# A change to a kernel

A Trainium2 kernel in raw Bass. Each change is traced through the code before it is run; then its result is given, and at the end why.

## The inputs

From the reference program:

~~~python
D_MODEL = 1024
BATCH = 1
SEQ = 256
DEPTH = 2
EPS = 1e-6
MIX_W = 512
N_BRANCH = 4
A_HEADS = 4
A_V_DIM = MIX_W // A_HEADS
A_QK_DIM = A_V_DIM // 2
ATTN_Q_BLOCK = 128
B_HEADS = 4
B_HEAD_DIM = MIX_W // B_HEADS
MOBA_BLOCK = 256
MOBA_TOPK = 3
MOBA_Q_CHUNK = 16
C_WIDTH = MIX_W
C_GROUPS = 8
C_GROUP_DIM = C_WIDTH // C_GROUPS
C_CONV = 4
LRU_C = 8.0
D_HEADS = 4
D_HEAD_DIM = MIX_W // D_HEADS
D_CONV = 4
DELTA_CHUNK = 64
IN_SIZES = (MIX_W, MIX_W, MIX_W,
            MIX_W, MIX_W, MIX_W,
            C_WIDTH, C_WIDTH,
            MIX_W, MIX_W, MIX_W, MIX_W,
            D_HEADS, D_HEADS)
IN_COLS = sum(IN_SIZES)
FFN_DENSE = 2816
N_EXPERTS = 8
TOP_K = 2
FFN_EXPERT = 3584
N_DENSE = (DEPTH + 1) // 2
N_MOE = DEPTH // 2
kernel_name = "hybrid_gated_parallel_mixers_moe"
~~~

The reference program's inputs, by name, type and shape:

~~~text
x: float32 [1, 256, 1024]
norm_mix: float32 [2, 1024]
norm_ffn: float32 [2, 1024]
norm_final: float32 [1024]
w_in: float32 [2, 1024, 6152]
lam_q1: float32 [2, 64]
lam_k1: float32 [2, 64]
lam_q2: float32 [2, 64]
lam_k2: float32 [2, 64]
a_subln: float32 [2, 128]
c_conv_w: float32 [2, 4, 512]
c_conv_b: float32 [2, 512]
c_w_a: float32 [2, 8, 64, 64]
c_b_a: float32 [2, 8, 64]
c_w_x: float32 [2, 8, 64, 64]
c_b_x: float32 [2, 8, 64]
c_lambda: float32 [2, 512]
d_conv_w: float32 [2, 4, 1536]
d_A_log: float32 [2, 4]
d_dt_bias: float32 [2, 4]
d_norm: float32 [2, 128]
w_gate: float32 [2, 1024, 4, 1024]
b_gate: float32 [2, 4, 1024]
w_branch: float32 [2, 4, 512, 1024]
w_out: float32 [2, 1024, 1024]
ffn_w1: float32 [1, 1024, 2816]
ffn_w3: float32 [1, 1024, 2816]
ffn_w2: float32 [1, 2816, 1024]
router: float32 [1, 1024, 8]
moe_w1: float32 [1, 8, 1024, 3584]
moe_w3: float32 [1, 8, 1024, 3584]
moe_w2: float32 [1, 8, 3584, 1024]
~~~

## The kernel

This version passes the check below. Parts that the changes do not touch are left out, as marked.

~~~python
import math
from contextlib import ExitStack
import concourse.bass as bass
from concourse import mybir
F32 = mybir.dt.float32
F32R = mybir.dt.float32r
I32 = mybir.dt.int32
ALU = mybir.AluOpType
ACT = mybir.ActivationFunctionType
AX = mybir.AxisListType.X
P = 128
LAYERS, SEQ, DM = 2, 256, 1024
TT = SEQ // P
KD = DM // P
MIX = 512
# ... lines 16 to 19 left out
UC = 256
UNIT = KD * UC
MIX_SLOTS, FFN_SLOTS = 2, 6
NEG = -1.0e30
LRU_C = 8.0
EXPERTS, TOP_K = 8, 2
FFN, FFE = 2816, 3584
CHUNK = UC
DENSE_CHUNKS, MOE_CHUNKS = FFN // CHUNK, FFE // CHUNK
OVERFLOWS = (TOP_K * SEQ) // (P + 1)
PASSES = EXPERTS + OVERFLOWS
# ... lines 31 to 36 left out
C_IDENT, C_ONES, C_TRI, C_TRIX, C_CAUSAL, C_NEGT = 0, 128, 256, 384, 512, 768
# ... lines 38 to 41 left out
C_COLS = C_HALF + 32
# ... lines 43 to 52 left out
class Order:
    def __init__(self, eng, own):
        self.eng, self.own, self.count, self.open = eng, own, {}, []
    def run(self, ins, sem=None):
        sem = self.own if sem is None else sem
        ins.then_inc(sem, 1)
        self.count[sem.name] = self.count.get(sem.name, 0) + 1
        if sem not in self.open:
            self.open.append(sem)
    def settle(self):
        for sem in self.open:
            self.eng.wait_ge(sem, self.count[sem.name])
        self.open = []
    def step(self, ins, sem=None):
        self.run(ins, sem)
        self.settle()
def mixer_schedule():
# ... lines 70 to 93 left out
    out += chain + attn + [("stage", 0)]
    for j in range(BRANCHES * 4):
        out.append(("branch", j))
        if j % 4 == 0 and j < 12:
# ... lines 98 to 107 stand in the diff
    return last
def hybrid_trunk(nc, x, consts, params, cdiag, mix_units, dense_units, moe_units, norm_final, out):
    with ExitStack() as ctx:
        def sb(name, shape, dt=F32):
            return ctx.enter_context(nc.sbuf_tensor(name, shape, dt))
# ... lines 113 to 117 left out
        con = sb("con", [P, C_COLS])
        par = sb("par", [P, P_COLS])
        h = sb("h", [P, TT, DM])
        raw = [sb(f"raw{i}", [P, UNIT])[:, :] for i in range(MIX_SLOTS)]
        w_hi = [sb(f"w_hi{i}", [P, UNIT])[:, :].bitcast(F32R) for i in range(2)]
# ... lines 123 to 128 stand in the diff
        work_c = sb("work_c", [P, 6, NB, SEQ])
        work_d = sb("work_d", [P, 12 * (SEQ + 3)])
        work_e = sb("work_e", [P, 3, NB * SEQ])
        dcv = sb("dcv", [P, 12, SEQ])
        zt = sb("zt", [P, TT, MIX])
        dexp = sb("dexp", [P, TT, HEADS, P])
        sm = sb("sm", [P, 2, 2, SEQ])
        wT = sb("wT", [P, 2, SEQ])
        def in_gates(b0, b1):
            return gates[:, b0:b1, :].rearrange("p k t -> p (k t)")
        xs = in_gates(0, 8).rearrange("p (a d) -> p a d", a=TT)
# ... lines 140 to 142 left out
        cpad = in_gates(24, 29)[:, 0:NB * (SEQ + 3)].rearrange("p (b t) -> p b t", b=NB)
        dtmp, dusel = (in_gates(b, b + 4).rearrange("p (t h d) -> p t h d", t=TT, h=HEADS) for b in (24, 28))
        ot = zt[:, :, :].rearrange("p t (h d) -> p t h d", h=HEADS)
        banks_all = ctx.enter_context(nc.psum_tensor("banks_all", [P, 8, 512], F32))
        psum = [banks_all[:, i, :] for i in range(8)]
        ident = con[:, C_IDENT:C_IDENT + P]
        ones = con[:, C_ONES:C_ONES + P]
        tri = con[:, C_TRI:C_TRI + P]
        trix = con[:, C_TRIX:C_TRIX + P]
# ... lines 152 to 162 left out
        def heads_of(view):
            return view.rearrange("p (t h d) -> p t h d", t=TT, h=HEADS)
# ... lines 165 to 174 left out
        oT = [view.rearrange("p (b t) -> p b t", b=NB) if view is not None else oT_c[:, :, :]
              for view in (work_e[:, 0, :], work_e[:, 1, :], None, work_e[:, 2, :])]
        staged = [(x_hi[:, 0:NB, :], x_lo[:, 0:NB, :]),
                  tuple(v.rearrange("p (b t) -> p b t", b=NB) for v in (st_hi, st_lo))]
        ffn_raw = raw + [work_c[:, 2 * i:2 * i + 2, :, :].rearrange("p a b t -> p (a b t)") for i in range(3)]
        ffn_raw += [dcv[:, 0:8, :].rearrange("p b t -> p (b t)")]
# ... lines 181 to 186 stand in the diff
        xsel = in_gates(16, 20).rearrange("p (k s) -> p k s", k=KD)
        yexp = in_gates(20, 24)
        at = [0]
        def cols(n):
# ... lines 191 to 203 left out
        def cols2(n):
            at2[0] += n
            return work_d[:, at2[0] - n:at2[0]]
        lg, eq, one1, one2, pick, gsel, member, vslot = (cols2(16) for _ in range(8))
# ... lines 208 to 216 stand in the diff
            sp_arg sp_exp c_conv_ready c_gates_psum c_tanh c_a_t c_coef c_sqrt c_gelu_arg c_gelu_tanh
            ba_psum ba_cols ba_act dg_ready
            d_conv_ready d_tanh_ready d_silu_ready d_tok_psum d_tok_ready d_ss_ready d_rs_ready
            d_unit_ready d_back_psum d_T_ready d_cum_psum d_gcum_ready d_args_ready d_exp_ready d_ub_ready
            d_kk_psum d_u_ready d_xy_init dusel_ready inv_p_psum inv_p_ready inv_x_psum xy_ready
            r0_ready v0_psum v0_ready s_psum s_ready ks_psum ks_taken r1_ready v1_psum v1_ready
            o_psum o_ss_ready o_rs_ready z_tanh d_out_ready d_oT_psum
            at_s_psum at_s_taken at_max_ready at_exp_ready at_w_ready at_t_psum at_t_ready at_o_psum
# ... lines 225 to 230 stand in the diff
        for name in names.split():
            S[name] = sem(name)
        slot_loaded = [sem(f"slot_loaded{i}") for i in range(FFN_SLOTS)]
        def clear_semaphores():
            nums = sorted(s.num for s in sem_list)
            assert nums == list(range(nums[0], nums[-1] + 1))
            with nc.Block() as block:
                @block.sync
                def _(sp):
                    sp.sem_clear(range(nums[0], nums[-1] + 1))
        with nc.Block() as block:
            @block.sync
            def _(sp):
                sp.dma_start(con[:, :], consts).then_inc(S["in_loaded"], 16)
                sp.dma_start(h[:, :, :], x.rearrange("(t p) d -> p t d", p=P)).then_inc(S["in_loaded"], 16)
                sp.wait_ge(S["in_loaded"], 32)
        clear_semaphores()
        def norm_act(act, o):
            for t in range(TT):
                o.run(act.activation(in_gates(8, 12), h[:, t, :], ACT.Square,
                                     scale=DM ** -0.5, accum_out=ss[:, t:t + 1]), S["sumsq_ready"])
                o.settle()
        def pool_rsqrt(pool, o, n, scale, eps, ready):
# ... lines 254 to 279 left out
        def norm_split_act(act, o):
            for t in range(TT):
                for q in range(2):
                    act.wait_ge(S["xraw_ready"], 2 * t + q + 1)
                    cut = (slice(None), slice(4 * q, 4 * q + 4), slice(t * P, (t + 1) * P))
                    o.run(act.activation(x_hi[cut], xraw[cut], ACT.Copy), S["x_hi_ready"])
        def norm_split_dve(dve, o):
            for t in range(TT):
                for q in range(2):
                    dve.wait_ge(S["x_hi_ready"], 2 * t + q + 1)
                    dve.wait_ge(S["xraw_ready"], 2 * t + q + 1)
                    cut = (slice(None), slice(4 * q, 4 * q + 4), slice(t * P, (t + 1) * P))
                    o.run(dve.tensor_tensor(x_lo[cut], xraw[cut], x_hi[cut].bitcast(F32), ALU.subtract),
                          S["x_lo_ready"])
        def softplus_dve(dve, o, n, sem_arg, sem_exp, count):
# ... lines 295 to 297 left out
            dve.wait_ge(sem_exp, count)
# ... lines 299 to 313 left out
        def mixer_block(layer):
            with nc.Block() as block:
                @block.sync
                def _(sp):
# ... lines 318 to 321 left out
                    for u in range(MIX_UNITS):
                        if u >= MIX_SLOTS:
                            sp.wait_ge(S["unit_lo"], 2 * (u - MIX_SLOTS) + 2)
                        sp.dma_start(raw[u % MIX_SLOTS],
                                     mix_units[bass.ds(layer, 1), u, :, :].rearrange("l p c -> p (l c)")
                                     ).then_inc(slot_loaded[u % MIX_SLOTS], 16)
                @block.tensor
                def _(pe):
                    def unit(u, k):
                        return [w[u % 2].rearrange("p (k c) -> p k c", k=k) for w in (w_hi, w_lo)]
                    def proj(j):
# ... lines 333 to 339 left out
                        if U_Z <= u < U_A or u in (16, 17, 22, 23):
                            def operands(a, b, k):
                                return x[b][:, k, f * P:(f + 1) * P], w[a][:, k, :]
                        else:
                            def operands(a, b, k):
# ... lines 345 to 563 left out
                def _(act):
# ... lines 565 to 567 left out
                    def split_hi(half):
                        u, f = divmod(half, 2)
                        if u < MIX_UNITS:
                            if u >= 2:
                                act.wait_ge(S["unit_done"], u - 1)
                            act.wait_ge(slot_loaded[u % MIX_SLOTS], 16 * (u // MIX_SLOTS + 1))
                            cut = (slice(None), slice(f * UNIT // 2, (f + 1) * UNIT // 2))
                            copy(w_hi[u % 2][cut], raw[u % MIX_SLOTS][cut], S["unit_hi"])
# ... lines 576 to 587 left out
                    def proj(j):
# ... lines 589 to 614 left out
                        else:
                            for f in range(2):
                                b = 2 * (u - U_GATE) + f
                                ins = act.activation(gates[:, b, :], bank[:, f, :], ACT.Tanh,
# ... lines 619 to 653 left out
                    def d_tok(part):
                        if part == 0:
                            d_tanh(2)
                        for n in ((0, 1, 2, 3), (4, 5))[part]:
# ... lines 658 to 660 left out
                            copy((qtok, ktok, vtok)[g][:, t], hb(psum[3 + n % 5]), S["d_tok_ready"],
                                 scale=0.5 if g == 2 else 1.0)
# ... lines 663 to 774 left out
                def _(dve):
                    o = Order(dve, S["dve_own"])
                    TMPD = dtmp
                    def split_lo(half):
                        u, f = divmod(half, 2)
                        if u < MIX_UNITS:
                            dve.wait_ge(S["unit_hi"], half + 1)
                            cut = (slice(None), slice(f * UNIT // 2, (f + 1) * UNIT // 2))
                            o.run(dve.tensor_tensor(w_lo[u % 2][cut], raw[u % MIX_SLOTS][cut],
                                                    w_hi[u % 2][cut].bitcast(F32),
                                                    ALU.subtract), S["unit_lo"])
# ... lines 786 to 813 left out
                    def conv(dst, src, w, n0, n1, bias, ready):
                        for tap in range(TAPS):
                            for b in range(n0, n1):
                                col = w[:, b * TAPS + tap:b * TAPS + tap + 1]
                                if tap == 0 and bias is None:
                                    ins = dve.tensor_scalar(dst[:, b, :], src[:, b, 0:SEQ], col, None, ALU.mult)
                                elif tap == 0:
                                    ins = dve.tensor_scalar(dst[:, b, :], src[:, b, 0:SEQ], col, bias[:, b:b + 1],
                                                            ALU.mult, ALU.add)
                                else:
                                    ins = dve.scalar_tensor_tensor(dst[:, b, :], src[:, b, tap:tap + SEQ], col,
# ... lines 825 to 976 left out
                    def at_s(i):
# ... lines 978 to 988 left out
                        scale = (64 if b == 0 else P) ** -0.5
# ... lines 990 to 1013 left out
                    def at_oT(b):
# ... lines 1015 to 1026 left out
                        else:
                            o.settle()
                            dve.sem_inc(S["a_out_ready"], 1)
# ... lines 1030 to 1082 left out
        AHEAD = 2
        def over_chunks(eng, n, step):
            with eng.Fori(0, n // 2) as j:
                step(2 * j, 0, j)
                step(2 * j + 1, 1, j)
            if n % 2:
                step(n - 1, 0, n // 2)
        def load_chunk(sp, source, base, base_half):
            def step(c, half, j):
                sp.wait_ge(S["h13_psum"], base + c + 1)
                for i in range(2):
                    sp.dma_start(ffn_raw[3 * half + i], source(3 * c + i)).then_inc(slot_loaded[3 * half + i], 16)
                sp.wait_ge(S["w2_used"], base + c + 1)
                sp.dma_start(ffn_raw[3 * half + 2], source(3 * c + 2)).then_inc(slot_loaded[3 * half + 2], 16)
            return step
        def pe_chunks(pe, n, base, base_half, xT, width, product):
            def up(c, half, j):
                pe.wait_ge(S["f_hT_ready"], base + c + 1)
                for i in range(2):
                    pe.wait_ge(slot_loaded[3 * half + i], (base_half + j + 1) * 16)
                    w = ffn_raw[3 * half + i].rearrange("p (k c) -> p k c", k=KD)
                    for f in range(2):
                        for k in range(KD):
                            last = pe.matmul(psum[2 * half + i][:, f * width:(f + 1) * width],
                                             w[:, k, f * P:(f + 1) * P], xT[:, k, :], start=(k == 0),
                                             stop=(k == KD - 1))
                last.then_inc(S["h13_psum"], 1)
            def down(c, half, j, first=False, final=False):
                pe.wait_ge(S["f_hT_ready"], base + c + AHEAD + 1)
                pe.wait_ge(slot_loaded[3 * half + 2], (base_half + j + 1) * 16)
                w = ffn_raw[3 * half + 2].rearrange("p (f c) -> p f c", f=2)
                for f in range(2):
                    last = product(hT[half][:, f * width:(f + 1) * width], w[:, f, :], first and f == 0,
                                   final and f == 1)
                last.then_inc(S["w2_used"], 1)
            up(0, 0, 0)
            up(1, 1, 0)
            down(0, 0, 0, first=True)
            with pe.Fori(0, (n - 2) // 2) as j:
                up(2 * j + 2, 0, j + 1)
                down(2 * j + 1, 1, j)
                up(2 * j + 3, 1, j + 1)
                down(2 * j + 2, 0, j + 1)
            if n % 2:
                up(n - 1, 0, n // 2)
                down(n - 2, 1, n // 2 - 1)
                down(n - 1, 0, n // 2, final=True)
            else:
                down(n - 1, 1, n // 2 - 1, final=True)
        def act_chunk(act, base, width):
            def step(c, half, j):
                act.wait_ge(S["h13_psum"], base + c + AHEAD + 1)
                act.wait_ge(S["f_hT_ready"], base + c + 1)
                act.activation(fth[half][:, 0:2 * width], psum[2 * half][:, 0:2 * width], ACT.Tanh,
                               scale=0.5).then_inc(S["f_tanh"], 1)
            return step
        def dve_chunk(dve, base, width):
            def step(c, half, j):
                n = 2 * width
                dve.wait_ge(S["f_tanh"], base + c + 1)
                dve.scalar_tensor_tensor(fs[half][:, 0:n], fth[half][:, 0:n], 1.0, psum[2 * half][:, 0:n],
                                         ALU.add, ALU.mult).then_inc(S["f_h_ready"], 1)
                dve.wait_ge(S["w2_used"], base + c + 1)
                dve.wait_ge(S["f_h_ready"], base + c + 1)
                dve.tensor_tensor(hT[half][:, 0:n], fs[half][:, 0:n], psum[2 * half + 1][:, 0:n],
                                  ALU.mult).then_inc(S["f_hT_ready"], 1)
            return step
        def dense_block():
            with nc.Block() as block:
                @block.sync
                def _(sp):
                    over_chunks(sp, DENSE_CHUNKS, load_chunk(
                        sp, lambda u: dense_units[bass.ds(u, 1), :, :].rearrange("l p c -> p (l c)"), 0, 0))
                    sp.wait_ge(S["w2_used"], DENSE_CHUNKS + AHEAD)
                @block.tensor
                def _(pe):
                    pe.sem_inc(S["h13_psum"], AHEAD)
                    pe.sem_inc(S["w2_used"], AHEAD)
                    norm_pe(pe)
                    pe.wait_ge(S["xraw_ready"], 4)
                    def product(lhsT, w, first, final):
                        for t in range(TT):
                            for n in range(2):
                                last = pe.matmul(psum[4 + 2 * t + n][:, :], lhsT[:, t * P:(t + 1) * P],
                                                 w[:, n * 512:(n + 1) * 512], start=first, stop=final)
                        return last
                    pe_chunks(pe, DENSE_CHUNKS, 0, 0, xraw, SEQ, product)
                @block.scalar
                def _(act):
                    norm_act(act, Order(act, S["act_own"]))
                    over_chunks(act, DENSE_CHUNKS, act_chunk(act, 0, SEQ))
# ... lines 1174 to 1177 left out
                def _(dve):
                    o = Order(dve, S["dve_own"])
                    dve.sem_inc(S["f_hT_ready"], AHEAD)
                    norm_dve(dve, o, par_of("norm_ffn"))
                    over_chunks(dve, DENSE_CHUNKS, dve_chunk(dve, 0, SEQ))
                    dve.wait_ge(S["w2_used"], DENSE_CHUNKS + AHEAD)
                    for t in range(TT):
                        for n in range(2):
                            v = h[:, t, n * 512:(n + 1) * 512]
# ... lines 1187 to 1210 stand in the diff
                    for t in range(TT):
                        for k in range(KD):
                            last = pe.matmul(psum[0][:, 8 * t:8 * t + 8], xraw[:, k, t * P:(t + 1) * P], r[:, k, :],
                                             start=(k == 0), stop=(k == KD - 1))
                    last.then_inc(S["rt_psum"], 1)
                    pe.wait_ge(S["rt_member"], 1)
                    m = member.rearrange("p (t e) -> p t e", t=TT)
                    pe.matmul(psum[1][:, 0:8], trix, m[:, 0, :], start=True, stop=True)
                    pe.matmul(psum[1][:, 8:16], ones, m[:, 0, :], start=True, stop=False)
                    pe.matmul(psum[1][:, 8:16], trix, m[:, 1, :], start=False, stop=True)
# ... lines 1221 to 1284 stand in the diff
                    erev = con[:, C_EREV:C_EREV + EXPERTS]
                    def te(c):
                        return c.rearrange("p (t e) -> p t e", t=TT)
                    def each_t(row):
                        return row.unsqueeze(1).to_broadcast([P, TT, EXPERTS])
                    def each_e(c):
                        return c.unsqueeze(2).to_broadcast([P, TT, EXPERTS])
                    def best(src, value, chosen):
                        o.step(dve.tensor_reduce(value, te(src), AX, ALU.max))
                        o.step(dve.tensor_tensor(te(eq), te(src), each_e(value), ALU.is_equal))
                        o.step(dve.tensor_tensor(te(eq), te(eq), each_t(erev), ALU.mult))
                        o.step(dve.tensor_reduce(fi, te(eq), AX, ALU.max))
                        o.step(dve.tensor_tensor(te(chosen), each_t(erev), each_e(fi), ALU.is_equal))
# ... lines 1298 to 1303 left out
                    o.step(dve.tensor_tensor(dm, m1, m0, ALU.subtract), S["rt_arg"])
# ... lines 1305 to 1314 left out
                    o.step(dve.tensor_scalar(over, psum[1][:, 16:24], float(P), None, ALU.is_gt))
                    o.step(dve.memset(onesE, 1.0))
                    o.step(dve.tensor_tensor_scan(incl, onesE, over, 0.0, ALU.mult, ALU.add))
                    o.step(dve.tensor_tensor(pos, incl, over, ALU.subtract))
                    so = slot_of.rearrange("p (t q) -> p t q", t=TT)
                    go = gate_of.rearrange("p (t q) -> p t q", t=TT)
# ... lines 1321 to 1327 stand in the diff
                        o.step(dve.scalar_tensor_tensor(sq, pos, float(q), over, ALU.is_equal, ALU.mult))
                        o.step(dve.tensor_tensor(tmp8, sq, eidx, ALU.mult))
                        o.step(dve.tensor_reduce(table[:, EXPERTS + q:EXPERTS + q + 1], tmp8, AX, ALU.add))
                        for src, dst, shift in ((vslot, so, -float(P)), (gsel, go, 0.0)):
                            o.step(dve.tensor_tensor(te(pick), te(src), each_t(sq), ALU.mult))
                            o.step(dve.tensor_reduce(fi, te(pick), AX, ALU.add))
# ... lines 1334 to 1366 stand in the diff
            with nc.If(layer < 1):
                dense_block()
            with nc.Else():
                moe_block()
            clear_semaphores()
        with nc.Block() as block:
            gain_row = raw[0][:, 0:DM]
            @block.sync
            def _(sp):
                sp.dma_start(gain_row, norm_final).then_inc(S["in_loaded"], 16)
                for t in range(TT):
                    sp.wait_ge(S["xs_ready"], t + 1)
                    sp.dma_start(out[t * P:(t + 1) * P, :], xs[:, t, :]).then_inc(S["out_stored"], 16)
                sp.wait_ge(S["out_stored"], TT * 16)
# ... lines 1381 to 1477 left out
~~~

## The check

Each version is built for the chip and then run in the instruction-level simulator with its race detector on. The run must end, and the outputs must be finite and agree with the reference within bounds. A version can fail by a data race, a semaphore race, a deadlock, NaN or inf, wrong values, a read of memory that it has not written, or a refusal by the build. The simulator fills memory that was never written with NaN and refuses most reads of bytes that still belong to an earlier tile.

## Change 1, to the kernel above

~~~diff
--- before.py
+++ after.py
@@ -98,10 +98,10 @@
             out.append(("stage", j // 4 + 1))
     out += [("out", j) for j in range(DM // UC)]
     return out
-def product3(pe, out, operands, n, hi_ready=None, lo_ready=None, count=0):
+def product3(pe, out, operands, n, hi_ready=None, lo_ready=None, count=None):
     for i, (a, b) in enumerate(((0, 0), (0, 1), (1, 0))):
         for k in range(n):
-            if k % (n // 2) == 0 and b == 0 and count:
+            if k % (n // 2) == 0 and b == 0 and count is not None:
                 pe.wait_ge(lo_ready if a else hi_ready, count + k // (n // 2))
             lhsT, rhs = operands(a, b, k)
             last = pe.matmul(out, lhsT, rhs, start=(i == 0 and k == 0), stop=(i == 2 and k == n - 1))
@@ -123,6 +123,8 @@
         w_lo = [sb(f"w_lo{i}", [P, UNIT])[:, :].bitcast(F32R) for i in range(2)]
         x_hi, x_lo = (sb(n, [P, KD, SEQ])[:, :, :].bitcast(F32R) for n in ("x_hi", "x_lo"))
         st_hi, st_lo = (sb(n, [P, 4 * SEQ])[:, :].bitcast(F32R) for n in ("st_hi", "st_lo"))
+        ht_hi, ht_lo = ([v[:, i * CHUNK:(i + 1) * CHUNK].bitcast(F32R) for i in range(2)]
+                        for v in (sb("ht_hi", [P, 2 * CHUNK]), sb("ht_lo", [P, 2 * CHUNK])))
         small = sb("small", [P, 512])
         gates = sb("gates", [P, BRANCHES * KD, SEQ])
         oT_c = sb("oT_c", [P, NB, SEQ])
@@ -181,6 +183,10 @@
         hT = [dexp[:, :, :, :].rearrange("p t h d -> p (t h d)")[:, i * 512:(i + 1) * 512] for i in range(2)]
         fth = [in_gates(28, 32)[:, i * 512:(i + 1) * 512] for i in range(2)]
         fs = [in_gates(24, 28)[:, i * 512:(i + 1) * 512] for i in range(2)]
+        hf = [zt[:, i, 0:CHUNK] for i in range(2)]
+        w_parts = [(w_hi[0], w_lo[0]), (w_hi[1], w_lo[1]),
+                   tuple(v.rearrange("p k t -> p (k t)") for v in (x_hi, x_lo))]
+        xsel_hi, xsel_lo = (v.rearrange("p (k s) -> p k s", k=KD) for v in (st_hi, st_lo))
         sel = sm[:, 0, :, 0:P]
         selg = sm[:, 1, :, 0:P]
         selgT = wT[:, 0, :]
@@ -208,9 +214,9 @@
         m0, m1, dm, em, p0, p1, fi = (cols2(2) for _ in range(7))
         cnt, over, pos, incl, tmp8, onesE = (cols2(EXPERTS) for _ in range(6))
         selq = cols2(OVERFLOWS * EXPERTS)
-        slot_of, gate_of = cols2(TT * PASSES), cols2(TT * PASSES)
-        table = cols2(PASSES + 1)
-        table_i = sb("table_i", [P, PASSES + 1], I32)
+        slot_of, gate_of = cols2(TT * (PASSES + 1)), cols2(TT * (PASSES + 1))
+        table = cols2(PASSES + 2)
+        table_i = sb("table_i", [P, PASSES + 2], I32)
         names = """in_loaded small_loaded act_own dve_own pool_own
             sumsq_ready rstd_ready xs_ready xT_psum xraw_ready x_hi_ready x_lo_ready
             unit_hi unit_lo unit_done proj_evac st_hi_ready st_lo_ready acc_hi_ready acc_lo_ready
@@ -225,6 +231,8 @@
             at_o_taken a_ss_ready a_rs_ready a_out_ready at_oT_psum lam_arg lam_exp
             c_out_ready oA_ready oB_ready oD_ready br_psum br_taken acc_ready out_psum
             h13_psum f_tanh f_h_ready f_hT_ready y_psum w13_used w2_used f_out_taken
+            h1_psum h3_psum hT_psum f_s_ready f_hi_ready f_lo_ready
+            loads_over w1_hi w1_lo w3_hi w3_lo w2_hi w2_lo xsel_ready xsel_hi_ready xsel_lo_ready
             rt_psum rt_arg rt_exp rt_member rank_psum table_ready
             sel_ready gather_psum gather_ready selT_psum selT_ready y_ready scat_psum scat_taken out_stored"""
         S = {}
@@ -1187,24 +1195,42 @@
                             o.run(dve.scalar_tensor_tensor(v, psum[4 + 2 * t + n][:, :], 0.5, v, ALU.mult, ALU.add))
                     o.settle()
         def moe_block():
-            n_passes = PASSES
+            n = MOE_CHUNKS
+            kinds = ("w1", "w3", "w2")
+            def half_of(view, f):
+                return view[:, f * UNIT // 2:(f + 1) * UNIT // 2]
             with nc.Block() as block:
                 @block.sync
                 def _(sp):
+                    def load(row, i, slot):
+                        sp.dma_start(ffn_raw[2 * i + slot], moe_units[row, :, :].rearrange("l p c -> p (l c)")
+                                     ).then_inc(slot_loaded[2 * i + slot], 16)
+                    def load_chunk_of(expert, c, q, slot):
+                        for i, kind in enumerate(kinds):
+                            sp.wait_ge(S[kind + "_lo"], 2 * q - 2)
+                            load(bass.ds((expert * n + c) * 3 + i, 1), i, slot)
+                    for c in range(2):
+                        for i in range(3):
+                            load(slice(3 * c + i, 3 * c + i + 1), i, c)
                     sp.wait_ge(S["table_ready"], 1)
-                    total = sp.value_load(table_i[0:1, PASSES:PASSES + 1], min_val=EXPERTS, max_val=PASSES)
-                    with sp.Fori(0, n_passes) as p:
+                    total = sp.value_load(table_i[0:1, PASSES + 1:PASSES + 2], min_val=EXPERTS, max_val=PASSES)
+                    with sp.Fori(0, PASSES) as p:
                         expert = sp.value_load(table_i[0:1, bass.ds(p, 1)], min_val=0, max_val=EXPERTS - 1)
+                        after = sp.value_load(table_i[0:1, bass.ds(p + 1, 1)], min_val=0, max_val=EXPERTS - 1)
                         with sp.If(p < total):
-                            over_chunks(sp, MOE_CHUNKS, load_chunk(
-                                sp, lambda u: moe_units[bass.ds(expert * (3 * MOE_CHUNKS) + u, 1), :, :]
-                                .rearrange("l p c -> p (l c)"), p * MOE_CHUNKS, p * (MOE_CHUNKS // 2)))
+                            with sp.Fori(0, (n - 2) // 2) as j:
+                                for k in range(2):
+                                    load_chunk_of(expert, 2 * j + 2 + k, p * n + 2 * j + 2 + k, k)
+                            for k in range(2):
+                                load_chunk_of(after, k, p * n + n + k, k)
                         with sp.Else():
                             sp.nop()
+                    for slot in slot_loaded:
+                        sp.wait_ge(slot, total * (n // 2 * 16) + 16)
+                    sp.sem_inc(S["loads_over"], 1)
                 @block.tensor
                 def _(pe):
-                    pe.sem_inc(S["h13_psum"], AHEAD)
-                    pe.sem_inc(S["w2_used"], AHEAD)
+                    pe.sem_inc(S["w2_used"], 1)
                     norm_pe(pe)
                     pe.wait_ge(S["xraw_ready"], 4)
                     r = par_of("router").rearrange("p (k e) -> p k e", k=KD)
@@ -1221,64 +1247,159 @@
                     pe.matmul(psum[1][:, 16:24], ones, m[:, 0, :], start=True, stop=False)
                     pe.matmul(psum[1][:, 16:24], ones, m[:, 1, :], start=False, stop=True).then_inc(S["rank_psum"], 1)
                     pe.wait_ge(S["table_ready"], 1)
-                    total = pe.value_load(table_i[0:1, PASSES:PASSES + 1], min_val=EXPERTS, max_val=PASSES)
-                    with pe.Fori(0, n_passes) as p:
+                    total = pe.value_load(table_i[0:1, PASSES + 1:PASSES + 2], min_val=EXPERTS, max_val=PASSES)
+                    def gather(p):
+                        for k in range(KD):
+                            for t in range(TT):
+                                last = pe.matmul(psum[6 + k // 4][:, (k % 4) * P:(k % 4 + 1) * P],
+                                                 xs[:, t, k * P:(k + 1) * P], sel[:, t, :], start=(t == 0),
+                                                 stop=(t == TT - 1))
+                        last.then_inc(S["gather_psum"], 1)
+                    def scatter(t, p):
+                        pe.wait_ge(S["y_ready"], p * 2 + 2)
+                        pe.wait_ge(S["selT_ready"], p + 1)
+                        pe.wait_ge(S["scat_taken"], p * 4 + 2 * t + 2)
+                        for m in range(2):
+                            last = pe.matmul(psum[6 + m][:, :], selgT[:, t * P:(t + 1) * P],
+                                             yexp[:, m * 512:(m + 1) * 512], start=True, stop=True)
+                        last.then_inc(S["scat_psum"], 1)
+                    def up(i, par_, q):
+                        w = [v.rearrange("p (k c) -> p k c", k=KD) for v in w_parts[i]]
+                        x = (xsel_hi, xsel_lo)
+                        product3(pe, psum[par_ if i == 0 else 2][:, 0:CHUNK],
+                                 lambda a, b, k: (x[b][:, k, :], w[a][:, k, :]), KD,
+                                 S[kinds[i] + "_hi"], S[kinds[i] + "_lo"], q * 2 + 1
+                                 ).then_inc(S[("h1_psum", "h3_psum")[i]], 1)
+                    def turn(par_, q):
+                        pe.wait_ge(S["f_h_ready"], q + 1)
+                        for f in range(2):
+                            last = pe.transpose(psum[3][:, f * P:(f + 1) * P], hf[par_][:, f * P:(f + 1) * P],
+                                                ident)
+                        last.then_inc(S["hT_psum"], 1)
+                    def down(par_, q, first=False, final=False):
+                        w = [v.rearrange("p (f c) -> p f c", f=2) for v in w_parts[2]]
+                        x = (ht_hi[par_], ht_lo[par_])
+                        pe.wait_ge(S["f_lo_ready"], q + 1)
+                        for i, (a, b) in enumerate(((0, 0), (0, 1), (1, 0))):
+                            for f in range(2):
+                                if b == 0:
+                                    pe.wait_ge(S["w2_lo" if a else "w2_hi"], q * 2 + f + 1)
+                                for m in range(2):
+                                    last = pe.matmul(psum[4 + m][:, :], x[b][:, f * P:(f + 1) * P],
+                                                     w[a][:, f, m * 512:(m + 1) * 512],
+                                                     start=first and i == 0 and f == 0, stop=final and i == 2 and f == 1)
+                        last.then_inc(S["w2_used"], 1)
+                    def step(par_, q):
+                        up(0, par_, q)
+                        turn(1 - par_, q - 1)
+                        up(1, par_, q)
+                        down(1 - par_, q - 1)
+                    pe.wait_ge(S["sel_ready"], 1)
+                    gather(0)
+                    with pe.Fori(0, PASSES) as p:
                         with pe.If(p < total):
-                            pe.wait_ge(S["sel_ready"], p + 1)
-                            pe.wait_ge(S["scat_taken"], p * 4 + 4)
-                            for k in range(KD):
-                                for t in range(TT):
-                                    last = pe.matmul(psum[6 + k // 4][:, (k % 4) * P:(k % 4 + 1) * P],
-                                                     xs[:, t, k * P:(k + 1) * P], sel[:, t, :], start=(t == 0),
-                                                     stop=(t == TT - 1))
-                            last.then_inc(S["gather_psum"], 1)
+                            q0 = p * n
+                            pe.wait_ge(S["xsel_lo_ready"], p * 2 + 2)
+                            up(0, 0, q0)
+                            scatter(0, p)
+                            up(1, 0, q0)
+                            scatter(1, p)
+                            up(0, 1, q0 + 1)
+                            turn(0, q0)
+                            pe.wait_ge(S["scat_taken"], p * 4 + 6)
                             for t in range(TT):
-                                last = pe.transpose(psum[4][:, t * P:(t + 1) * P], selg[:, t, :], ident)
+                                last = pe.transpose(psum[6][:, t * P:(t + 1) * P], selg[:, t, :], ident)
                             last.then_inc(S["selT_psum"], 1)
-                            pe.wait_ge(S["gather_ready"], p * 2 + 2)
-                            pe.wait_ge(S["selT_ready"], p + 1)
-                            def product(lhsT, w, first, final):
-                                for n in range(2):
-                                    last = pe.matmul(psum[4 + n][:, :], lhsT, w[:, n * 512:(n + 1) * 512],
-                                                     start=first, stop=final)
-                                return last
-                            pe_chunks(pe, MOE_CHUNKS, p * MOE_CHUNKS, p * (MOE_CHUNKS // 2), xsel, P, product)
-                            pe.wait_ge(S["y_ready"], p * 2 + 2)
-                            for t in range(TT):
-                                if t == 1:
-                                    pe.wait_ge(S["scat_taken"], p * 4 + 6)
-                                for n in range(2):
-                                    last = pe.matmul(psum[6 + n][:, :], selgT[:, t * P:(t + 1) * P],
-                                                     yexp[:, n * 512:(n + 1) * 512], start=True, stop=True)
-                                last.then_inc(S["scat_psum"], 1)
+                            up(1, 1, q0 + 1)
+                            down(0, q0, first=True)
+                            with pe.Fori(0, (n - 2) // 2) as j:
+                                for k in range(2):
+                                    step(k, q0 + 2 * j + 2 + k)
+                            pe.wait_ge(S["sel_ready"], p + 2)
+                            pe.wait_ge(S["selT_ready"], p + 2)
+                            gather(p + 1)
+                            turn(1, q0 + n - 1)
+                            down(1, q0 + n - 1, final=True)
                         with pe.Else():
                             pe.nop()
+                    for t in range(TT):
+                        scatter(t, total)
                 @block.scalar
                 def _(act):
                     norm_act(act, Order(act, S["act_own"]))
+                    def split_hi(i, q, slot, loads):
+                        act.wait_ge(slot_loaded[2 * i + slot], loads * 16)
+                        for f in range(2):
+                            act.activation(half_of(w_parts[i][0], f), half_of(ffn_raw[2 * i + slot], f),
+                                           ACT.Copy).then_inc(S[kinds[i] + "_hi"], 1)
+                    for i in range(2):
+                        split_hi(i, 0, 0, 1)
+                    for m in range(2):
+                        act.activation(yexp[:, m * 512:(m + 1) * 512], con[:, 0:512], ACT.Copy,
+                                       scale=0.0).then_inc(S["y_ready"], 1)
+                    act.activation(selgT, con[:, 0:SEQ], ACT.Copy, scale=0.0).then_inc(S["selT_ready"], 1)
                     act.wait_ge(S["rt_arg"], 1)
                     act.activation(em, dm, ACT.Exp).then_inc(S["rt_exp"], 1)
                     act.wait_ge(S["table_ready"], 1)
-                    total = act.value_load(table_i[0:1, PASSES:PASSES + 1], min_val=EXPERTS, max_val=PASSES)
-                    with act.Fori(0, n_passes) as p:
+                    total = act.value_load(table_i[0:1, PASSES + 1:PASSES + 2], min_val=EXPERTS, max_val=PASSES)
+                    def xsel_split(p):
+                        for m in range(2):
+                            act.wait_ge(S["xsel_ready"], p * 2 + m + 1)
+                            act.activation(xsel_hi[:, 4 * m:4 * m + 4, :], xsel[:, 4 * m:4 * m + 4, :],
+                                           ACT.Copy).then_inc(S["xsel_hi_ready"], 1)
+                    def hidden_hi(par_, q):
+                        act.wait_ge(S["hT_psum"], q + 1)
+                        act.activation(ht_hi[par_], psum[3][:, 0:CHUNK], ACT.Copy).then_inc(S["f_hi_ready"], 1)
+                    def step(par_, q, pairs, first=False, p=None):
+                        act.wait_ge(S["h1_psum"], q + 1)
+                        act.activation(fth[par_][:, 0:CHUNK], psum[par_][:, 0:CHUNK], ACT.Tanh,
+                                       scale=0.5).then_inc(S["f_tanh"], 1)
+                        if not first:
+                            hidden_hi(1 - par_, q - 1)
+                        split_hi(0, q + 1, 1 - par_, pairs + 1 + par_)
+                        act.wait_ge(S["h3_psum"], q + 1)
+                        split_hi(1, q + 1, 1 - par_, pairs + 1 + par_)
+                        act.wait_ge(S["w2_used"], q + 1)
+                        split_hi(2, q, par_, pairs + 1)
+                    xsel_split(0)
+                    with act.Fori(0, PASSES) as p:
                         with act.If(p < total):
+                            q0, pairs = p * n, p * (n // 2)
+                            step(0, q0, pairs, first=True)
+                            step(1, q0 + 1, pairs)
                             act.wait_ge(S["selT_psum"], p + 1)
-                            act.activation(selgT, psum[4][:, 0:SEQ], ACT.Copy).then_inc(S["selT_ready"], 1)
-                            over_chunks(act, MOE_CHUNKS, act_chunk(act, p * MOE_CHUNKS, P))
-                            act.wait_ge(S["w2_used"], p * MOE_CHUNKS + MOE_CHUNKS + AHEAD)
-                            for n in range(2):
-                                act.activation(yexp[:, n * 512:(n + 1) * 512], psum[4 + n][:, :],
+                            act.activation(selgT, psum[6][:, 0:SEQ], ACT.Copy).then_inc(S["selT_ready"], 1)
+                            with act.Fori(0, (n - 2) // 2) as j:
+                                for k in range(2):
+                                    step(k, q0 + 2 * j + 2 + k, pairs + j + 1)
+                            hidden_hi(1, q0 + n - 1)
+                            xsel_split(p + 1)
+                            act.wait_ge(S["w2_used"], q0 + n + 1)
+                            for m in range(2):
+                                act.activation(yexp[:, m * 512:(m + 1) * 512], psum[4 + m][:, :],
                                                ACT.Copy).then_inc(S["y_ready"], 1)
                         with act.Else():
                             act.nop()
                 @block.gpsimd
                 def _(pool):
                     norm_pool(pool, Order(pool, S["pool_own"]))
+                    pool.wait_ge(S["table_ready"], 1)
+                    total = pool.value_load(table_i[0:1, PASSES + 1:PASSES + 2], min_val=EXPERTS, max_val=PASSES)
+                    with pool.Fori(0, PASSES) as p:
+                        with pool.If(p < total):
+                            with pool.Fori(0, n // 2) as j:
+                                for k in range(2):
+                                    for f in range(2):
+                                        pool.wait_ge(S["w2_hi"], (p * n + 2 * j + k) * 2 + f + 1)
+                                        pool.tensor_tensor(half_of(w_parts[2][1], f), half_of(ffn_raw[4 + k], f),
+                                                           half_of(w_parts[2][0], f).bitcast(F32),
+                                                           ALU.subtract).then_inc(S["w2_lo"], 1)
+                        with pool.Else():
+                            pool.nop()
                 @block.vector
                 def _(dve):
                     o = Order(dve, S["dve_own"])
-                    dve.sem_inc(S["f_hT_ready"], AHEAD)
-                    dve.sem_inc(S["scat_taken"], 4)
+                    dve.sem_inc(S["scat_taken"], 2)
                     norm_dve(dve, o, par_of("norm_ffn"))
                     o.settle()
                     eidx = con[:, C_EIDX:C_EIDX + EXPERTS]
@@ -1321,7 +1442,10 @@
                     o.run(dve.tensor_copy(so[:, :, 0:EXPERTS], te(vslot)))
                     o.run(dve.tensor_copy(go[:, :, 0:EXPERTS], te(gsel)))
                     o.run(dve.tensor_copy(table[:, 0:EXPERTS], eidx))
-                    o.run(dve.tensor_scalar(table[:, PASSES:PASSES + 1], incl[:, EXPERTS - 1:EXPERTS], float(EXPERTS),
+                    o.run(dve.memset(so[:, :, PASSES:PASSES + 1], -1.0))
+                    o.run(dve.memset(go[:, :, PASSES:PASSES + 1], 0.0))
+                    o.run(dve.memset(table[:, PASSES:PASSES + 1], 0.0))
+                    o.run(dve.tensor_scalar(table[:, PASSES + 1:PASSES + 2], incl[:, EXPERTS - 1:EXPERTS], float(EXPERTS),
                                             None, ALU.add))
                     for q in range(OVERFLOWS):
                         sq = selq[:, q * EXPERTS:(q + 1) * EXPERTS]
@@ -1334,33 +1458,85 @@
                             o.step(dve.tensor_scalar(dst[:, :, EXPERTS + q], fi, shift, None, ALU.add))
                     o.settle()
                     o.step(dve.tensor_copy(table_i[:, :], table), S["table_ready"])
-                    total = dve.value_load(table_i[0:1, PASSES:PASSES + 1], min_val=EXPERTS, max_val=PASSES)
+                    total = dve.value_load(table_i[0:1, PASSES + 1:PASSES + 2], min_val=EXPERTS, max_val=PASSES)
                     iota = con[:, C_IOTA:C_IOTA + P]
                     gain = par_of("norm_ffn")
-                    with dve.Fori(0, n_passes) as p:
+                    def select(p):
+                        for t in range(TT):
+                            dve.tensor_scalar(sel[:, t, :], iota, so[:, t, bass.ds(p, 1)], None, ALU.is_equal)
+                        for t in range(TT):
+                            ins = dve.tensor_scalar(selg[:, t, :], iota, so[:, t, bass.ds(p, 1)],
+                                                    go[:, t, bass.ds(p, 1)], ALU.is_equal, ALU.mult)
+                        ins.then_inc(S["sel_ready"], 1)
+                    def xsel_gain(p):
+                        dve.wait_ge(S["gather_psum"], p + 1)
+                        for m in range(2):
+                            dve.tensor_tensor(xsel[:, 4 * m:4 * m + 4, :],
+                                              psum[6 + m][:, :].rearrange("p (k s) -> p k s", k=4),
+                                              gain[:, 4 * m:4 * m + 4].unsqueeze(2).to_broadcast([P, 4, P]),
+                                              ALU.mult).then_inc(S["xsel_ready"], 1)
+                    def xsel_split(p):
+                        for m in range(2):
+                            dve.wait_ge(S["xsel_hi_ready"], p * 2 + m + 1)
+                            cut = (slice(None), slice(4 * m, 4 * m + 4), slice(None))
+                            dve.tensor_tensor(xsel_lo[cut], xsel[cut], xsel_hi[cut].bitcast(F32),
+                                              ALU.subtract).then_inc(S["xsel_lo_ready"], 1)
+                    def split_lo(i, q, slot):
+                        for f in range(2):
+                            dve.wait_ge(S[kinds[i] + "_hi"], q * 2 + f + 1)
+                            dve.tensor_tensor(half_of(w_parts[i][1], f), half_of(ffn_raw[2 * i + slot], f),
+                                              half_of(w_parts[i][0], f).bitcast(F32),
+                                              ALU.subtract).then_inc(S[kinds[i] + "_lo"], 1)
+                    def hidden_lo(par_, q):
+                        dve.wait_ge(S["f_hi_ready"], q + 1)
+                        dve.tensor_tensor(ht_lo[par_], psum[3][:, 0:CHUNK], ht_hi[par_].bitcast(F32),
+                                          ALU.subtract).then_inc(S["f_lo_ready"], 1)
+                    def scatter_add(t, p):
+                        dve.wait_ge(S["scat_psum"], p * 2 + t + 1)
+                        for m in range(2):
+                            v = h[:, t, m * 512:(m + 1) * 512]
+                            dve.scalar_tensor_tensor(v, psum[6 + m][:, :], 0.5, v, ALU.mult,
+                                                     ALU.add).then_inc(S["scat_taken"], 1)
+                    def step(par_, q, first_pass=None):
+                        dve.wait_ge(S["f_tanh"], q + 1)
+                        dve.scalar_tensor_tensor(fs[par_][:, 0:CHUNK], fth[par_][:, 0:CHUNK], 1.0,
+                                                 psum[par_][:, 0:CHUNK], ALU.add, ALU.mult
+                                                 ).then_inc(S["f_s_ready"], 1)
+                        if first_pass is None:
+                            hidden_lo(1 - par_, q - 1)
+                        split_lo(0, q + 1, 1 - par_)
+                        if first_pass is not None:
+                            scatter_add(0, first_pass)
+                        dve.wait_ge(S["h3_psum"], q + 1)
+                        dve.wait_ge(S["f_s_ready"], q + 1)
+                        dve.tensor_tensor(hf[par_], fs[par_][:, 0:CHUNK], psum[2][:, 0:CHUNK],
+                                          ALU.mult).then_inc(S["f_h_ready"], 1)
+                        split_lo(1, q + 1, 1 - par_)
+                        if first_pass is not None:
+                            scatter_add(1, first_pass)
+                    select(0)
+                    for i in range(2):
+                        split_lo(i, 0, 0)
+                    xsel_gain(0)
+                    xsel_split(0)
+                    with dve.Fori(0, PASSES) as p:
                         with dve.If(p < total):
-                            for t in range(TT):
-                                dve.tensor_scalar(sel[:, t, :], iota, so[:, t, bass.ds(p, 1)], None, ALU.is_equal)
-                            for t in range(TT):
-                                ins = dve.tensor_scalar(selg[:, t, :], iota, so[:, t, bass.ds(p, 1)],
-                                                        go[:, t, bass.ds(p, 1)], ALU.is_equal, ALU.mult)
-                            ins.then_inc(S["sel_ready"], 1)
+                            q0 = p * n
+                            step(0, q0, first_pass=p)
+                            step(1, q0 + 1)
                             dve.wait_ge(S["gather_psum"], p + 1)
-                            for q in range(2):
-                                dve.tensor_tensor(xsel[:, 4 * q:4 * q + 4, :],
-                                                  psum[6 + q][:, :].rearrange("p (k s) -> p k s", k=4),
-                                                  gain[:, 4 * q:4 * q + 4].unsqueeze(2).to_broadcast([P, 4, P]),
-                                                  ALU.mult).then_inc(S["gather_ready"], 1)
-                            over_chunks(dve, MOE_CHUNKS, dve_chunk(dve, p * MOE_CHUNKS, P))
-                            dve.wait_ge(S["scat_taken"], p * 4 + 4)
-                            for t in range(TT):
-                                dve.wait_ge(S["scat_psum"], p * 2 + t + 1)
-                                for n in range(2):
-                                    v = h[:, t, n * 512:(n + 1) * 512]
-                                    dve.scalar_tensor_tensor(v, psum[6 + n][:, :], 0.5, v, ALU.mult,
-                                                             ALU.add).then_inc(S["scat_taken"], 1)
+                            dve.wait_ge(S["selT_psum"], p + 1)
+                            select(p + 1)
+                            with dve.Fori(0, (n - 2) // 2) as j:
+                                for k in range(2):
+                                    step(k, q0 + 2 * j + 2 + k)
+                            xsel_gain(p + 1)
+                            hidden_lo(1, q0 + n - 1)
+                            xsel_split(p + 1)
                         with dve.Else():
                             dve.nop()
+                    for t in range(TT):
+                        scatter_add(t, total)
         with nc.Fori(0, LAYERS) as layer:
             mixer_block(layer)
             clear_semaphores()
~~~

### Trace

1. Hunks in order.
   - `product3`: default `count=None`, test `count is not None`.
   - New SBUF `ht_hi`, `ht_lo` ([P,512] fp32 each).
   - Views `hf` on zt, `w_parts` on w_hi/w_lo/x_hi/x_lo, `xsel_hi/lo` on st_hi/st_lo.
   - `slot_of`, `gate_of`, `table`, `table_i` gain a column; about twenty new semaphores.
   - `moe_block` SP: six loads ahead, then loads gated by `w*_lo`, including the next pass's first two chunks.
   - PE: split products, banks 0/1 (h1), 2 (h3), 3 (turn), 4/5 (down), 6/7 (gather, scatter, selT); scatter is delayed one pass.
   - ACT: high parts, tanh, zero seeds for yexp/selgT. Pool: low part of w2. DVE: other low parts, select, scatter_add.

2. `product3`. A symbolic `count` can no longer be judged by truth value, so the new test suits `q * 2 + 1`. Other callers are left out; one passing no count still does no wait. For n=8 the waits fall at k=0 and 4, values 2q+1 and 2q+2. `half_of` f=0 is 1024 columns, i.e. k=0..3 of 256 each. They match.

3. Space. Growth is 4096 bytes plus a word of `table_i`. Printed large tensors come to about 196 KiB (gates 32, work_c 24, raw/w_hi/w_lo/x parts 16 each, and so on) before `con`, `par` and unprinted allocations. The Trainium skill's SBUF page gives about 208 KiB usable. P_COLS and lines 113 to 117 are left out, so the total cannot be formed; a residual risk.

4. Loads. n=14. The initial loads put chunks 0 and 1 in slots 2i and 2i+1. Chunk q waits `2 * q - 2`, i.e. both low halves of chunk q-2; q=2 gives 2. Low follows high on the same half, so the raw slot is free. Each pass adds 6 loads from the loop plus 1 of `after` per slot, so the end value is 16(7·total+1), equal to `total * (n // 2 * 16) + 16`. ACT's last step (q=13, par 1, pairs=6) waits 6+1+1=8 loads on slot 0: chunk 14 is that slot's 8th. Only one DMA per semaphore is in flight, since the next is issued after the low parts that followed the previous wait. Closed.

5. Table edge. In pass 10, `p + 1` is 11=PASSES: `table[:, PASSES]` is memset 0, `so` is -1 and `go` is 0. For total below PASSES, an unused overflow has sq=0, so table 0, slot -128 and gate 0. iota finds no match. Total is at PASSES+1, within PASSES+2 columns. The memsets are in `o.run` and settled by later `o.step`s, before `table_ready`.

6. Zero seeds: who writes yexp and selgT before `scatter(0, 0)`? ACT writes both from `con[:, 0:512]` and `con[:, 0:SEQ]` with scale 0.0 (identity, ones, triangles), incrementing `y_ready` to 2 and `selT_ready` to 1; PE waits 2 and 1. Does the early write to yexp, in_gates(20,24), meet xraw, which the router still reads? xraw's place is on left-out lines. Printed MoE uses are xs 0-8, a square scratch at 8-12, xsel 16-20, yexp 20-24, fs 24-28, fth 28-32, which leaves 8-16 for a view of xraw's size. Not provable from print, but nothing printed overlaps.

7. Weight parts. `split_hi(0, q+1)` overwrites w_hi[0] after `h1_psum >= q+1`, which follows the last matmul of up(0,q); the tensor-engine page states that MATMULs finish in program order. w3 is likewise behind `h3_psum`. w2 waits `w2_used >= q+1`: seed 1 plus downs 0..q-1. Pool's x_lo write waits `w2_hi`, behind that same wait. Pool reads `ffn_raw[4 + k]`, which is SBUF, so the ban on GpSimd in PSUM is not touched.

8. Banks 0 to 3. up(0,q+2) rewrites bank par; tanh and fs of chunk q must be over. PE has passed turn(q), which waits `f_h_ready >= q+1`; hf follows `f_s_ready`, and fs follows `f_tanh`. Bank 2: up(1,q+1) comes after turn(q), behind hf(q). Bank 3: turn(q) comes after down(q-1), which waited `f_lo_ready >= q`; the low read follows ACT's high read through `f_hi_ready`. At pass start, up(0,0,14) follows turn(1,13). No two engines share a bank unordered.

9. Banks 4 and 5. down(first=True) of pass p+1 must not overtake ACT's copy to yexp. scatter(0,p+1) earlier on PE waits `y_ready >= 2(p+1)+2`, which includes pass p's two copies. The start flag is on i==0, f==0 once per bank, covering all 512 columns. Closed.

10. Banks 6 and 7, pass 0. gather(0), then DVE gain; PE waits `xsel_lo_ready >= 2` before scatter(0). scat_taken is seeded 2: scatter(0) needs 2, scatter(1) needs 4, the selT transpose needs 6. gather(1) waits `selT_ready >= 2`, so ACT has copied bank 6. After the last pass, scatter(0,total) has no `xsel_lo_ready` wait: can it overwrite the gather before DVE reads it? It waits `y_ready >= 2·total+2`, and ACT produces that only after `xsel_split(p + 1)` has waited `xsel_ready` for both halves. Closed.

11. Removed DVE wait `scat_taken >= p*4+4`. It guarded h, read and written by the same engine; the Vector page says a same-engine read-after-write needs a semaphore. scatter_add(0,p+1) waits `scat_psum`, incremented only after PE waited `scat_taken >= 4p+6`, all four adds of pass p. The order survives through PE. For xsel, DVE's own re-read waits `xsel_hi_ready`, behind ACT's wait on `xsel_ready`. hf waits `f_s_ready` explicitly.

12. Other reuse. sel and selg are rewritten by select(p+1) after `gather_psum >= p+1` and `selT_psum >= p+1`. selgT is rewritten after `selT_psum`, behind both scatters on PE. yexp is rewritten after w2_used = q0+15, also behind them. hf[par] at q+2 follows `h3_psum >= q+3`, after turn(q). ht_hi[par] at q+2 follows turn(q+2), after down(q). st_hi is rewritten after `xsel_ready`, which follows gather(p+1), after all ups.

13. Deadlock, middle step q=5. PE up(0,5) needs w1 chunk 5, made by ACT and DVE in step 4. turn(4) needs hf(4) from DVE step 4. up(1,5) needs w3 of step 4. down(4) needs f_lo(4): DVE step 5 after ACT's hidden_hi(4), which needs turn(4); and w2 chunk 4, split at the end of ACT step 4 behind w2_used 5, i.e. down(3). SP's in-order block on w2_lo of chunk q-2 is released two steps back. No cycle.

14. Deadlock, ends. First step: DVE does split_lo(0,1), scatter_add(0), hf, split_lo(1,1), scatter_add(1); PE does scatter(0), up(1,0), scatter(1), up(0,1), turn(0). scatter(1) needs only add 0, and turn needs hf; both precede add 1. Pass end: PE gather, turn(13), down(13); DVE gain, hidden_lo, xsel_split; ACT hidden_hi, xsel_split, w2_used. Each wait points backwards. Closed.

15. Values. w_hi/w_lo times xsel_hi/xsel_lo drops only low×low. h1 comes out [token, 256]; turn transposes hf per 128 columns into the lhsT form that down uses. The 0.5 of the silu is still in scatter_add. F32R operands are written as F32R by ACT, DVE or Pool; whether the builder accepts Pool as the producer, the Trainium skill does not say.

16. Weighing. No fault is found in the printed lines. The riskiest new access is the last scatter over banks 6 and 7, closed by `scatter`'s `y_ready` wait behind ACT's `xsel_split(p + 1)`. What remains is SBUF space, xraw's hidden place and the builder's view of the Pool F32R output. The forecast is a pass.

Verdict before the run: it passes the check (chance of passing: 77 in 100).

### Result

The version passed the check.

## Why change 1 passed

A near version failed with a data race:

~~~text
PsumBankConflict: PSUM bank conflict (core 0): Activation READ(banks_all) and the earlier PE WRITE(banks_all) both use PSUM bank 0, partitions 0-31, and nothing orders them: the earlier instruction is PE instruction #6338 and engine Activation is only synchronized with PE instructions through #6321.
Prior Instruction I-6652 :  PE Matmult out=[dt.float32@banks_all_set+256:[[4096, 128], [1, 256]]] in=[dt.float32r@w_hi1_set+1536:[[2048, 128], [1, 256]], dt.float32r@st_lo_set+768:[[1024, 128], [1, 128]]] start_tensor_calc=False stop_tensor_calc=False tile_size=(128, 128) tile_position=(0, 0) 
[cut]
~~~

From that version to this one:

~~~diff
--- before.py
+++ after.py
@@ -1267,5 +1267,5 @@
                         w = [v.rearrange("p (k c) -> p k c", k=KD) for v in w_parts[i]]
                         x = (xsel_hi, xsel_lo)
-                        product3(pe, psum[par_][:, i * CHUNK:(i + 1) * CHUNK],
+                        product3(pe, psum[par_ if i == 0 else 2][:, 0:CHUNK],
                                  lambda a, b, k: (x[b][:, k, :], w[a][:, k, :]), KD,
                                  S[kinds[i] + "_hi"], S[kinds[i] + "_lo"], q * 2 + 1
@@ -1274,5 +1274,5 @@
                         pe.wait_ge(S["f_h_ready"], q + 1)
                         for f in range(2):
-                            last = pe.transpose(psum[2 + par_][:, f * P:(f + 1) * P], hf[par_][:, f * P:(f + 1) * P],
+                            last = pe.transpose(psum[3][:, f * P:(f + 1) * P], hf[par_][:, f * P:(f + 1) * P],
                                                 ident)
                         last.then_inc(S["hT_psum"], 1)
@@ -1350,5 +1350,5 @@
                     def hidden_hi(par_, q):
                         act.wait_ge(S["hT_psum"], q + 1)
-                        act.activation(ht_hi[par_], psum[2 + par_][:, 0:CHUNK], ACT.Copy).then_inc(S["f_hi_ready"], 1)
+                        act.activation(ht_hi[par_], psum[3][:, 0:CHUNK], ACT.Copy).then_inc(S["f_hi_ready"], 1)
                     def step(par_, q, pairs, first=False, p=None):
                         act.wait_ge(S["h1_psum"], q + 1)
@@ -1490,5 +1490,5 @@
                     def hidden_lo(par_, q):
                         dve.wait_ge(S["f_hi_ready"], q + 1)
-                        dve.tensor_tensor(ht_lo[par_], psum[2 + par_][:, 0:CHUNK], ht_hi[par_].bitcast(F32),
+                        dve.tensor_tensor(ht_lo[par_], psum[3][:, 0:CHUNK], ht_hi[par_].bitcast(F32),
                                           ALU.subtract).then_inc(S["f_lo_ready"], 1)
                     def scatter_add(t, p):
@@ -1510,5 +1510,5 @@
                         dve.wait_ge(S["h3_psum"], q + 1)
                         dve.wait_ge(S["f_s_ready"], q + 1)
-                        dve.tensor_tensor(hf[par_], fs[par_][:, 0:CHUNK], psum[par_][:, CHUNK:2 * CHUNK],
+                        dve.tensor_tensor(hf[par_], fs[par_][:, 0:CHUNK], psum[2][:, 0:CHUNK],
                                           ALU.mult).then_inc(S["f_h_ready"], 1)
                         split_lo(1, q + 1, 1 - par_)
~~~

The easiest place to break is the tanh of chunk q against PE's next product. ACT waits only `S["h1_psum"], q + 1`, then reads `psum[par_][:, 0:CHUNK]`. PE goes on to `up(1, ...)`, with no wait for that read. The line that keeps this right is `psum[par_ if i == 0 else 2][:, 0:CHUNK]`: h3 goes to bank 2.

The near version put h3 in `psum[par_][:, i * CHUNK:(i + 1) * CHUNK]`. Its message shows this: the PE write is at offset 256 of the bank, with `w_hi1` and `st_lo`, so it is an h3 matmul. The Activation read of bank 0 is the tanh, since the other ACT reads of PSUM there use other banks. The columns are disjoint, but the bank and partitions 0-31 are shared. The rule is in both the message and the Trainium skill's PSUM page, which guards by bank × quadrant, disjoint columns included.

Bank 2 is then free of ACT: the turn moved to `psum[3]`. Its reader, hf, increments `f_h_ready`, which `turn` awaits before the next `up(1, ...)`. Bank 3 is reused only after `down`'s wait on `f_lo_ready`. Bank 0 or 1 is rewritten two chunks later, behind the `turn` whose `f_h_ready` follows `f_s_ready` and `f_tanh`.

The trace in hindsight. The forecast was right. Step 8 decided it: its tanh, `turn` and `f_lo_ready` orders hold, and it has h3 in bank 2. It did not name the tanh against `up(1, q)` as the danger; step 16 put the greatest risk on the last scatter instead.

Step 1 is false in "about twenty new semaphores": the two new lines of names hold 6 and 10, so 16.

Steps 3, 6 and 15 left three doubts open: the SBUF total, the place of xraw, and the builder's view of Pool's F32R output. The first two rested on left-out lines. The pass settles all three for the build and the simulator; a run on a chip is not run.

To carry over. When products are moved between PSUM banks, list for each bank which engine may still be reading any column while PE writes another, and find the wait that orders them; disjoint columns of one bank do not help.
